# A change to a kernel

A Trainium2 kernel in raw Bass. Each change is traced through the code before it is run; then its result is given, and at the end why.

## The inputs

From the reference program:

~~~python
D_MODEL = 1024
BATCH = 1
SEQ = 256
DEPTH = 2
DEC_BATCH = 8
DEC_SEQ = 4
PAST_LEN = 1024
PAGE_SIZE = 128
N_HEADS_A = 8
HEAD_DIM_A = 64
MOBA_BLOCK = 256
MOBA_TOPK = 3
Q_CHUNK = 16
N_HEADS_R = 4
KEY_DIM_R = 128
VAL_DIM_R = 128
RET_CHUNK = 128
D_FF = 2816
EPS = 1e-6
NEG_INF = -1e30
W_A = N_HEADS_A * HEAD_DIM_A
W_RK = N_HEADS_R * KEY_DIM_R
W_RV = N_HEADS_R * VAL_DIM_R
SPLITS = (W_A, W_A, W_A, W_RK, W_RK, W_RV, W_RV, D_MODEL, D_MODEL)
D_IN = W_A * 3 + W_RK * 2 + W_RV * 2 + D_MODEL * 2
kernel_name = 'moba_retention_macaron_decode_step'
_drawn_inputs = setup_inputs
def setup_inputs(seed: int = 0) -> dict:
    key = jax.random.key(seed)
    ks = jax.random.split(key, 32)
    f32 = jnp.float32
    n_pages = PAST_LEN // PAGE_SIZE
    n_used = DEC_BATCH * n_pages
    n_pool = n_used + max(1, n_used // 4)
    def nrm(k, shape, scale):
        return jax.random.normal(k, shape, f32) * scale
    def gain(k, shape):
        return 1.0 + 0.05 * jax.random.normal(k, shape, f32)
    perm = jax.random.permutation(ks[5], n_pool).astype(jnp.int32)
    return {
        'x_prompt': nrm(ks[0], (BATCH, SEQ, D_MODEL), 1.0),
        'x_sample': nrm(ks[1], (DEC_BATCH, DEC_SEQ, D_MODEL), 1.0),
        'cache_k': nrm(ks[2], (DEPTH, n_pool, PAGE_SIZE, N_HEADS_A, HEAD_DIM_A), 1.0),
        'cache_v': nrm(ks[3], (DEPTH, n_pool, PAGE_SIZE, N_HEADS_A, HEAD_DIM_A), 1.0),
        'state_ret': nrm(ks[4], (DEPTH, DEC_BATCH, N_HEADS_R, KEY_DIM_R, VAL_DIM_R), 1.0),
        'page_table': perm[:n_used].reshape(DEC_BATCH, n_pages),
        'g_ffn1': gain(ks[6], (DEPTH, D_MODEL)),
        'w1_ffn1': nrm(ks[7], (DEPTH, D_MODEL, D_FF), D_MODEL ** -0.5),
        'w3_ffn1': nrm(ks[8], (DEPTH, D_MODEL, D_FF), D_MODEL ** -0.5),
        'w2_ffn1': nrm(ks[9], (DEPTH, D_FF, D_MODEL), D_FF ** -0.5),
        'g_mix': gain(ks[10], (DEPTH, D_MODEL)),
        'w_in': nrm(ks[11], (DEPTH, D_MODEL, D_IN), D_MODEL ** -0.5),
        'g_q': gain(ks[12], (DEPTH, HEAD_DIM_A)),
        'g_k': gain(ks[13], (DEPTH, HEAD_DIM_A)),
        'gn_gain': gain(ks[14], (DEPTH, W_RV)),
        'gn_bias': nrm(ks[15], (DEPTH, W_RV), 0.02),
        'w_pa': nrm(ks[16], (DEPTH, W_A, D_MODEL), W_A ** -0.5),
        'w_pr': nrm(ks[17], (DEPTH, W_RV, D_MODEL), W_RV ** -0.5),
        'w_o': nrm(ks[18], (DEPTH, D_MODEL, D_MODEL), D_MODEL ** -0.5),
        'g_ffn2': gain(ks[19], (DEPTH, D_MODEL)),
        'w1_ffn2': nrm(ks[20], (DEPTH, D_MODEL, D_FF), D_MODEL ** -0.5),
        'w3_ffn2': nrm(ks[21], (DEPTH, D_MODEL, D_FF), D_MODEL ** -0.5),
        'w2_ffn2': nrm(ks[22], (DEPTH, D_FF, D_MODEL), D_FF ** -0.5),
    }
def setup_inputs(seed=0):
    import zlib
    import numpy as np
    out = dict(_drawn_inputs(seed))
    spreads = {}
    factors = {'gn_bias': 6.427, 'g_q': 2.889}
    for name, (base, spread) in spreads.items():
        noise = np.random.default_rng([zlib.crc32(name.encode()), seed]).standard_normal(out[name].shape)
        drawn = base * np.exp(spread * noise) if base else spread * noise
        out[name] = __import__('jax').numpy.asarray(drawn.astype(out[name].dtype))
    for name, factor in factors.items():
        out[name] = (out[name] * factor).astype(out[name].dtype)
    return out
~~~

## The kernel

This version passes the check below. Parts that the changes do not touch are left out, as marked.

~~~python
from contextlib import ExitStack
import math
import numpy as np
import concourse.bass as bass
from concourse import mybir
F32 = mybir.dt.float32
F32R = mybir.dt.float32r
I32 = mybir.dt.int32
ALU = mybir.AluOpType
ACT = mybir.ActivationFunctionType
AX = mybir.AxisListType.X
ds = bass.ds
P = 128
D_MODEL, D_FF, DEPTH = 1024, 2816, 2
SEQ, DEC_BATCH, DEC_SEQ = 256, 8, 4
TS = DEC_BATCH * DEC_SEQ
T = SEQ + TS
PAST, PAGE, N_POOL = 1024, 128, 80
N_PAGES = PAST // PAGE
H_A, D_A = 8, 64
H_R, D_R = 4, 128
EPS = 1e-6
NEG = -1e30
SCALE_A = D_A ** -0.5
KC = D_MODEL // P
# ... lines 26 to 29 left out
DP = D_MODEL // CW
F_PARTS = ((0, 8), (8, 15), (15, 22))
# ... lines 32 to 36 left out
PROJ = ZIN + Z_SLABS
WO = PROJ + 2 * DP
# ... lines 39 to 42 left out
ZQ, ZK, ZV, ZQR, ZKR, ZVR, TOK, ZGR, ZGA, ZN = 0, 4, 8, 12, 16, 20, 24, 40, 44, 52
# ... lines 44 to 55 left out
def slope(h):
    return 2.0 ** (-8.0 * (h + 1.0) / H_A)
def log_decay(h):
    return math.log(1.0 - 2.0 ** (-5.0 - h))
def constants():
# ... lines 61 to 70 left out
    s8 = np.array([8.0 * slope(x) for x in h])
# ... lines 72 to 94 left out
    def __init__(self, sem, per_layer, credit=0, step=1):
        self.sem, self.per_layer, self.credit, self.step = sem, per_layer, credit, step
    def after(self, layer, n):
        return (layer * self.per_layer + (n + self.credit)) * self.step
def trunk(nc, x_prompt, x_sample, cache_k, cache_v, state_ret, page_table, g_ffn1, w1_ffn1, w3_ffn1, w2_ffn1,
# ... lines 100 to 102 left out
    with ctx:
        def sb(name, shape, dt=F32):
            return ctx.enter_context(nc.sbuf_tensor(name, shape, dt))
# ... lines 106 to 111 stand in the diff
        w_hi = sb("w_hi", [P, 2, SLAB], F32R)
        w_lo = sb("w_lo", [P, 2, SLAB], F32R)
# ... lines 114 to 117 left out
        pages = sb("pages", [1, DEC_BATCH * N_PAGES], I32)
# ... lines 119 to 136 left out
        kd_tok = over("kd_tok", [P, 3, 512], F32, TOK * chunk + 6144)
        vr_tok = over("vr_tok", [P, 3, 512], F32, TOK * chunk + 12288)
# ... lines 139 to 142 left out
        mg_hi = over("mg_hi", [P, KC, T], F32R, TOK * chunk)
        mg_lo = over("mg_lo", [P, KC, T], F32R, (TOK + KC) * chunk)
        stage = over("stage", [P, 3, D_MODEL], F32, 0)
        k_tok = o_all[:, :, :, :].rearrange("p a c t -> p (a c t)")[:, 0:1536].rearrange("p (t n) -> p t n", t=3)
        oT, orT = o_all[:, 0], o_all[:, 1]
        wk = work[:, :, :].rearrange("p a n -> p (a n)")
        squares = wk[:, 0:KC * T].rearrange("p (c t) -> p c t", c=KC)
        pair_flat = pair_buf[:, :, :, :, :].rearrange("p a b c t -> p (a b c t)")
        qk_squares = pair_flat.rearrange("p (c t) -> p c t", c=8)
        squares_r = pair_flat[:, 0:4 * T].rearrange("p (c t) -> p c t", c=4)
        state_p = pair_flat[:, 4 * T:4 * T + 512].rearrange("p (h e) -> p h e", h=H_R)
        S = attn_s[:, :].rearrange("p (g k) -> p g k", g=2)
        state = attn_s[:, 0:2048].rearrange("p (a b e) -> p a b e", a=2, b=8)
        kT = work[:, :, :].rearrange("p s (j n) -> p s j n", j=4)
# ... lines 157 to 168 stand in the diff
        ident, ones, heads = cst("ident"), cst("ones"), cst("heads")
        ps = ctx.enter_context(nc.psum_tensor("ps", [P, 8, 512], F32))
# ... lines 171 to 180 left out
        x_done = signal("x_done", 3 * DP, 4)
# ... lines 182 to 187 left out
        h_done = signal("h_done", 12)
# ... lines 189 to 195 left out
        kv_stored = signal("kv_stored", 4, 0, 16)
        state_loaded = [signal(f"state_loaded{s}", 2, 0, 16) for s in range(2)]
        state_stored = [signal(f"state_stored{s}", 2, 0, 16) for s in range(2)]
# ... lines 199 to 204 stand in the diff
        gn_mean, gn_cen, gn_sq, gn_var, gn_ln, gn_rstd = (signal(n) for n in ("gn_mean", "gn_cen", "gn_sq", "gn_var", "gn_ln", "gn_rstd"))
# ... lines 206 to 211 stand in the diff
        kv_used = signal("kv_used", 64, 4)
        kt_act = signal("kt_act", 32, 1)
        kt_dve = signal("kt_dve", 32, 1)
        pv_evac, pv_tr, pv_out = signal("pv_evac", 2), signal("pv_tr", 2), signal("pv_out", 2)
# ... lines 216 to 221 left out
        proj_read = signal("proj_read", DP, 2)
        merged = signal("merged", DP)
        mg_hi_done = signal("mg_hi_done", DP)
        mg_done = signal("mg_done", DP)
# ... lines 226 to 241 left out
        def _(sp):
            def load(layer, pair, slot, src, chunks, col):
                sp.wait_ge(split_done.sem, split_done.after(layer, 0) - 1 + (pair * 2 + slot))
                k0, k1 = chunks
                n = k1 - k0
                dst = raw[:, slot, 0:n * CW].rearrange("p (k f) -> p k f", k=n)
                sp.dma_start(dst, src[ds(layer, 1), :, k0:k1, ds(col, CW)].rearrange("l p k f -> p (l k) f"))\
                    .then_inc(raw_loaded[slot].sem, 16)
            with sp.Fori(0, DEPTH) as layer:
# ... lines 251 to 266 left out
                def load_state(h):
                    src = state_ret[ds(layer, 1), :, h, :, :].rearrange("l b d e -> d (l b) e")
# ... lines 269 to 332 left out
        def _(act):
# ... lines 334 to 350 left out
            with act.Fori(0, DEPTH) as layer:
# ... lines 352 to 420 left out
                def unit_step(g, i, s):
                    hi(i + (ZIN // 2 + 2 + 4 * g + s), 1 - s)
                    act.wait_ge(sc_done.sem, sc_done.after(layer, 8 * g + s - 1) + i * 2)
                    for half in range(2):
                        act.wait_ge(kv_used.sem, kv_used.after(layer, 16 * g + 2 * s + half + 1) + i * 4)
                        act.activation(kT[:, s, 2 * half, :], ps[:, 4, :], ACT.Copy).then_inc(kt_act.sem, 1)
# ... lines 427 to 431 left out
                for tr, bank, tok in ((0, 0, v_tok), (1, 4, vr_tok), (3, 4, k_tok)):
                    act.wait_ge(tr_done.sem, tr_done.after(layer, tr + 1))
                    act.activation(tok[:, 0:2, :], ps[:, bank:bank + 2, :], ACT.Copy)
                    act.activation(tok[0:TS, 2, :], ps[0:TS, bank + 2, :], ACT.Copy).then_inc(tok_act.sem, 1)
# ... lines 436 to 438 left out
                def sample_exp(g):
                    act.wait_ge(sm_bias.sem, sm_bias.after(layer, g + 1))
                    for n in range(5):
                        cols = slice(256 * n, min(256 * n + 256, PAST + TS))
                        last = act.activation(S[:, g, cols], S[:, g, cols], ACT.Exp, bias=small[:, g, 8 + n:9 + n],
                                              scale=SCALE_A, accum_out=small[:, g, 16 + n:17 + n])
                    last.then_inc(sm_exp.sem, 1)
                def sample_transposed(g):
                    act.wait_ge(sm_tr.sem, sm_tr.after(layer, g + 1))
                    act.activation(probT[:, g].rearrange("p n r -> p (n r)").rearrange("p (a m) -> p a m", a=2),
                                   ps[:, 4:6, :], ACT.Copy).then_inc(sm_tr_act.sem, 1)
# ... lines 450 to 459 left out
                hi_slab(PROJ + 1, 4)
                def heads_out(g):
# ... lines 462 to 485 stand in the diff
                        hi_, tile = i % 4, i // 4
                        cols = slice(0, P) if tile == 0 else slice(P, 3 * P)
                        last = act.activation(prob_p[hb][:, hi_, cols], prob_p[hb][:, hi_, cols], ACT.Exp,
                                              bias=mx[:, 8 * hb + i:8 * hb + i + 1],
                                              scale=SCALE_A, accum_out=small[:, hb, i:i + 1])
                    last.then_inc(pp_exp.sem, 1)
                def prompt_out(hb):
# ... lines 493 to 507 stand in the diff
                prompt_out(0)
# ... lines 509 to 514 stand in the diff
                def merge_hi(i):
                    act.wait_ge(merged.sem, merged.after(layer, i + 1))
                    act.activation(mg_hi[:, 2 * i:2 * i + 2, :], hid_f[:, i % 2], ACT.Copy).then_inc(mg_hi_done.sem, 1)
                for i in range(1, DP):
                    hi_slab(PROJ + 2 * i, 4)
                    hi_slab(PROJ + 2 * i + 1, 4)
                    if i > 1:
# ... lines 522 to 529 stand in the diff
                rms(2, 1, G_FFN2)
                rms(2, 2, G_FFN2)
# ... lines 532 to 536 left out
            for t in range(3):
                rows = P if t < 2 else TS
                act.activation(stage[0:rows, t, 0:512], ps[0:rows, 2 * t, :], ACT.Copy).then_inc(last_act.sem, 1)
        @block.tensor
        def _(pe):
# ... lines 542 to 546 left out
            for c in range(KC):
                for t in range(3):
                    rows = P if t < 2 else TS
# ... lines 550 to 571 stand in the diff
                    last.then_inc(rms_sum.sem, 1)
                def ffn(f, r, first_up, first_down):
                    def up_pair(i, buf):
# ... lines 575 to 577 left out
                        for s in range(2):
                            slab(i + first_up // 2, s, 4 * buf + 2 * s, h_hi, h_lo, 0, KC)
                    pe.wait_ge(up_read.sem, up_read.after(layer, f * UP_PAIRS - 1))
                    first_slab(r, first_up // 2)
                    slab(first_up // 2, 1, 2, h_hi, h_lo, 0, KC)
# ... lines 583 to 585 left out
                    with pe.Fori(0, DP // 2) as t:
                        for n in range(6):
                            k0, k1 = F_PARTS[n % 3]
                            bank = 4 + 2 * (n // 3)
                            if n % 3 == 0:
                                pe.wait_ge(x_done.sem, x_done.after(layer, (0, 2 * DP)[f] + n // 3 - 1) + t * 2)
# ... lines 592 to 611 left out
                def unit_step(g, i, s):
                    def transposes(half):
                        pe.wait_ge(kt_act.sem, kt_act.after(layer, 16 * g + 2 * s + half) + i * 4)
# ... lines 615 to 646 left out
                def token_major(zc, bank):
                    for c in range(4):
                        for t in range(3):
                            rows = P if t < 2 else TS
# ... lines 651 to 672 left out
                def transpose_probs(g):
# ... lines 674 to 676 left out
                    pe.transpose(ps[0:TS, 6, 0:P], S[:, g, PAST:PAST + TS], ident).then_inc(sm_tr.sem, 1)
# ... lines 678 to 681 left out
                for s in range(2):
                    z_free(GR1 + s)
                    slab((ZIN + GR1) // 2, s, 2 * s, h_hi, h_lo, 0, KC)
# ... lines 685 to 687 left out
                def value_units(g, first, last_):
                    if first == 0:
# ... lines 690 to 696 stand in the diff
                        for j in range(4):
                            rows = slice(32 * j, 32 * j + 32)
                            last = pe.matmul(ps[rows, 7, :], probT[:, g, n, rows], kv[:, n % 2, j, :],
                                             start=False, stop=n == N_PAGES - 1, skip_group_check=True)
                            if j % 2:
# ... lines 702 to 711 stand in the diff
                        pe.wait_ge(ret_in.sem, ret_in.after(layer, h))
                    else:
                        pe.wait_ge(z_done.sem, z_done.after(layer, Z_SLABS))
                    kr, qr = z[:, ZKR + h, :], z[:, ZQR + h, :]
# ... lines 716 to 723 stand in the diff
                    cols = slice(h * D_R, (h + 1) * D_R)
# ... lines 725 to 768 stand in the diff
                    else:
                        pe.wait_ge(pp_tr_act.sem, pp_tr_act.after(layer, hb))
                        pe.wait_ge(pp_tr_dve.sem, pp_tr_dve.after(layer, hb))
# ... lines 772 to 816 stand in the diff
                rows = P if t < 2 else TS
                for c in range(KC):
                    last = pe.transpose(ps[0:rows, 2 * t + c // 4, (c % 4) * P:(c % 4 + 1) * P], xT[:, c, t * P:t * P + rows], ident)
            last.then_inc(last_tr.sem, 1)
        @block.vector
        def _(dve):
# ... lines 823 to 830 left out
            dve.sem_inc(proj_read.sem, 2)
# ... lines 832 to 836 left out
            for c in range(0, KC, 2):
                dve.tensor_copy(xT[:, c:c + 2, :], ps[:, c:c + 2, 0:T]).then_inc(x_done.sem, 1)
            dve.wait_ge(gains_done.sem, 1)
            with dve.Fori(0, DEPTH) as layer:
# ... lines 841 to 845 left out
                def lo(pair, slot, chunks=KC):
                    dve.wait_ge(hi_done.sem, hi_done.after(layer, 2 * pair + slot + 1))
# ... lines 848 to 850 left out
                def lo_slab(n, chunks=KC):
                    lo(n // 2, n % 2, chunks)
                def x_add(i, slab_n, bank, factor):
                    dve.wait_ge(slab_used.sem, slab_used.after(layer, slab_n + 1))
                    dve.scalar_tensor_tensor(xT[:, 2 * i:2 * i + 2, :], ps[:, bank:bank + 2, 0:T], factor,
                                             xT[:, 2 * i:2 * i + 2, :], ALU.mult, ALU.add).then_inc(x_done.sem, 1)
# ... lines 857 to 965 left out
                for t in range(3):
                    rows = P if t < 2 else TS
# ... lines 968 to 972 left out
                dve.tensor_tensor(S[:, :, PAST:PAST + TS], ps[:, 7, 0:2 * TS].rearrange("p (g t) -> p g t", g=2),
                                  cst("newb").rearrange("p (g t) -> p g t", g=2), ALU.add).then_inc(new_read.sem, 1)
# ... lines 975 to 977 left out
                def sample_bias(g):
# ... lines 979 to 992 left out
                    dve.tensor_scalar(sg[:, 8:13], drop, sg[:, 39:40], None, ALU.add).then_inc(sm_bias.sem, 1)
                def sample_norm(g):
# ... lines 995 to 998 left out
                    dve.tensor_scalar(S[:, g, :], S[:, g, :], sg[:, 23:24], None, ALU.mult).then_inc(sm_norm.sem, 1)
                def sample_transposed(g):
                    dve.wait_ge(sm_tr.sem, sm_tr.after(layer, g + 1))
                    dve.tensor_copy(probT_new[:, g, :], ps[0:TS, 6, 0:P]).then_inc(sm_tr_dve.sem, 1)
# ... lines 1003 to 1007 left out
                lo_slab(ZIN + GR1 + 1)
# ... lines 1009 to 1011 left out
                lo_slab(PROJ, 4)
                z_copy(GR1 + 1, z_place(GR1 + 1), 1)
                sample_transposed(1)
# ... lines 1015 to 1029 stand in the diff
                    dve.scalar_tensor_tensor(st, st, math.exp(log_decay(h) * DEC_SEQ), ps[:, 3:5, :], ALU.mult, ALU.add)\
                       .then_inc(ret_dve.sem, 1)
                def values_out(g):
                    dve.wait_ge(kv_used.sem, kv_used.after(layer, 48 + 16 * g))
# ... lines 1034 to 1056 stand in the diff
                    link(dve.tensor_reduce(m[:, 4:8], prob_p[hb][:, :, P:384], AX, ALU.max))
                    dve.tensor_scalar(m, m, -SCALE_A, None, ALU.mult).then_inc(pp_max.sem, 1)
                def prompt_norm(hb):
# ... lines 1060 to 1062 left out
                    dve.tensor_tensor(prob_p[hb][:, :, 0:P], prob_p[hb][:, :, 0:P], m[:, 0:4].unsqueeze(2).to_broadcast([P, 4, P]), ALU.mult)
                    dve.tensor_tensor(prob_p[hb][:, :, P:384], prob_p[hb][:, :, P:384], m[:, 4:8].unsqueeze(2).to_broadcast([P, 4, 2 * P]), ALU.mult)\
                       .then_inc(pp_norm.sem, 1)
                def prompt_transposed(hb):
                    dve.wait_ge(pp_tr.sem, pp_tr.after(layer, hb + 1))
# ... lines 1068 to 1099 stand in the diff
                        dve.wait_ge(mg_done.sem, mg_done.after(layer, i - 1))
                    r = z_place(Z_SLABS - DP + i)
                    dve.tensor_tensor(silu[:, i % 2], z[:, r:r + 2, :], ps[:, bank:bank + 2, 0:T], ALU.mult)
                    a = ZGA + 2 * i
                    dve.tensor_tensor(hid_f[:, i % 2], z[:, a:a + 2, :], ps[:, bank + 2:bank + 4, 0:T], ALU.mult).then_inc(proj_read.sem, 1)
                    dve.wait_ge(proj_read.sem, proj_read.after(layer, i + 1))
                    dve.tensor_tensor(hid_f[:, i % 2], hid_f[:, i % 2], silu[:, i % 2], ALU.add).then_inc(merged.sem, 1)
                def merge_lo(i):
                    dve.wait_ge(mg_hi_done.sem, mg_hi_done.after(layer, i + 1))
                    dve.tensor_tensor(mg_lo[:, 2 * i:2 * i + 2, :], hid_f[:, i % 2], mg_hi[:, 2 * i:2 * i + 2, :].bitcast(F32), ALU.subtract)\
                       .then_inc(mg_done.sem, 1)
                for i in range(1, DP):
                    lo_slab(PROJ + 2 * i, 4)
                    merge(i - 1)
                    lo_slab(PROJ + 2 * i + 1, 4)
                    if i > 1:
# ... lines 1116 to 1134 stand in the diff
                assert links[0] == LINKS, links
            dve.wait_ge(last_tr.sem, 1)
            for t in range(3):
                rows = P if t < 2 else TS
                dve.tensor_copy(stage[0:rows, t, 512:1024], ps[0:rows, 2 * t + 1, :]).then_inc(last_dve.sem, 1)
# ... lines 1140 to 1142 left out
_OUTS = [(1, SEQ, D_MODEL), (DEC_BATCH, DEC_SEQ, D_MODEL), (DEPTH, 1, SEQ, H_A, D_A), (DEPTH, 1, SEQ, H_A, D_A),
         (DEPTH, 1, H_R, D_R, D_R), (DEPTH, DEC_BATCH, DEC_SEQ, H_A, D_A), (DEPTH, DEC_BATCH, DEC_SEQ, H_A, D_A),
# ... lines 1145 to 1156 left out
~~~

## The check

Each version is built for the chip and then run in the instruction-level simulator with its race detector on. The run must end, and the outputs must be finite and agree with the reference within bounds. A version can fail by a data race, a semaphore race, a deadlock, NaN or inf, wrong values, a read of memory that it has not written, or a refusal by the build. The simulator fills memory that was never written with NaN and refuses most reads of bytes that still belong to an earlier tile. The race detector takes semaphore waits and drains, with what follows from them, as order. Queue order serves between TensorE's matmuls and transposes, except in the row-tile case below; on another engine it does not order a compute instruction's write after an earlier compute instruction's read, whatever the distance. It also counts as data races, when nothing orders them, two engines on one PSUM bank and 32-partition quadrant, reads included; two matmuls from different row tiles of one tiling mode into one bank and quadrant; and two Pool instructions in which different Q7 cores both read or both write the same 16 partitions, the cores being counted from each operand's start partition. A wait on an engine's compute instruction covers its earlier compute instructions. Most reads of SBUF or PSUM bytes last written under another tensor's name are refused, padding included.

## Change 1, to the kernel above

~~~diff
--- before.py
+++ after.py
@@ -106,6 +106,7 @@
         def signal(name, per_layer=1, credit=0, step=1):
             return Signal(ctx.enter_context(nc.semaphore(name)), per_layer, credit, step)
         xT = sb("xT", [P, KC, T])
+        h_at = nc.sbuf_base
         h_hi = sb("h_hi", [P, KC, T], F32R)
         h_lo = sb("h_lo", [P, KC, T], F32R)
         raw = sb("raw", [P, 2, SLAB])
@@ -157,12 +158,13 @@
         probT = wk[:, 0:2048].rearrange("p (g n r) -> p g n r", g=2, n=N_PAGES)
         probT_new = wk[0:TS, 2048:2304].rearrange("p (g r) -> p g r", g=2)
         v_masked = wk[0:TS, 2304:3328].rearrange("p (b e) -> p b e", b=8)
-        inner = wk[:, 3328:3712]
-        inner_s = wk[0:TS, 3712:3744]
-        q_dec = wk[:, 3744:3776]
-        prob_p = [v.rearrange("p (h k) -> p h k", h=4) for v in (wk[:, 0:1536], pair_flat[:, 0:1536])]
-        probT_p = wk[:, 1536:3072].rearrange("p (h k) -> p h k", h=4)
-        o_sample = oT[:, 0:2, 0:256]
+        probT_p = wk[:, 2304:3840].rearrange("p (h k) -> p h k", h=4)
+        h_free = nc.alloc_sbuf_tensor_at("h_free", [P, 2, KC * T], F32, offset=h_at)
+        prob_p = [h_free[:, n, 0:1536].rearrange("p (h k) -> p h k", h=4) for n in range(2)]
+        inner = [h_free[:, n, 1536:1920] for n in range(2)]
+        inner_s = [h_free[0:TS, n, 1920:1952] for n in range(2)]
+        q_dec = [h_free[:, n, 1952:1984] for n in range(2)]
+        o_sample = kd_tok[:, 0, :]
         def cst(name, lo=0, hi=None):
             at, n = C_AT[name]
             return const[:, at + lo:at + (n if hi is None else hi)]
@@ -199,6 +201,9 @@
         state_p_stored = signal("state_p_stored", 1, 0, 16)
         inner_done = signal("inner_done", H_R)
         ret_in = signal("ret_in", H_R)
+        ret_o = signal("ret_o", H_R)
+        ret_masked = signal("ret_masked", H_R)
+        ret_o_read = signal("ret_o_read", H_R)
         ret_out = signal("ret_out", H_R)
         ret_act = signal("ret_act", H_R)
         ret_dve = signal("ret_dve", H_R)
@@ -206,6 +211,7 @@
         gr_silu, or_done, or_hi_done, or_lo_done = (signal(n) for n in ("gr_silu", "or_done", "or_hi_done", "or_lo_done"))
         pp_scores, pp_max, pp_exp, pp_norm, pp_tr, pp_tr_act, pp_tr_dve, pp_out, pp_read = (
             signal(n, 2) for n in ("pp_scores", "pp_max", "pp_exp", "pp_norm", "pp_tr", "pp_tr_act", "pp_tr_dve", "pp_out", "pp_read"))
+        pp_even = signal("pp_even", 2)
         pp_biased = signal("pp_biased", 2)
         new_scores, new_read = signal("new_scores"), signal("new_read")
         kv_loaded = [signal(f"kv_loaded{s}", 16, 0, 64) for s in range(2)]
@@ -462,24 +468,24 @@
                     act.wait_ge(pv_tr.sem, pv_tr.after(layer, g + 1))
                     for half in range(2):
                         rows = slice(64 * half, 64 * half + 64)
-                        src = ps[rows, 5, :].rearrange("p (c j h q) -> p c j h q", c=4, j=4, q=4)[:, :, :, half, :]
+                        src = ps[rows, 7, :].rearrange("p (c j h q) -> p c j h q", c=4, j=4, q=4)[:, :, :, half, :]
                         last = act.activation(oT[rows, :, SEQ + 16 * g:SEQ + 16 * g + 16].rearrange("p c (j q) -> p c j q", j=4),
                                               src, ACT.Copy)
                     last.then_inc(pv_out.sem, 1)
                 act.wait_ge(kv_stored.sem, kv_stored.after(layer, 4))
                 for h in range(H_R):
+                    act.wait_ge(ret_o.sem, ret_o.after(layer, h + 1))
+                    act.activation(orT[:, h, :], ps[:, 1, 0:T], ACT.Copy).then_inc(ret_o_read.sem, 1)
                     act.wait_ge(ret_out.sem, ret_out.after(layer, h + 1))
-                    act.activation(orT[:, h, :], ps[:, 1, 0:T], ACT.Copy)
                     act.activation(state_p[:, h, :], ps[:, 2, 0:P], ACT.Copy).then_inc(ret_act.sem, 1)
                     if h == 0:
                         act.wait_ge(z_done.sem, z_done.after(layer, 18))
                         act.activation(z[:, ZGA:ZGA + KC, :], z[:, ZGA:ZGA + KC, :], ACT.Sigmoid).then_inc(gates_done.sem, 1)
                     if h == 1:
-                        heads_out(0)
                         act.wait_ge(z_done.sem, z_done.after(layer, Z_SLABS))
                         act.activation(z[:, ZV:ZV + 4, :], z[:, ZV:ZV + 4, :], ACT.Sigmoid)
                         act.activation(z[:, ZVR:ZVR + 4, :], z[:, ZVR:ZVR + 4, :], ACT.Sigmoid).then_inc(gates_done.sem, 1)
-                heads_out(1)
+                heads_out(0)
                 def prompt_exp(hb):
                     act.wait_ge(pp_max.sem, pp_max.after(layer, hb + 1))
                     for i in range(8):
@@ -493,15 +499,15 @@
                     act.wait_ge(pp_tr.sem, pp_tr.after(layer, hb + 1))
                     if hb:
                         act.wait_ge(pp_out.sem, pp_out.after(layer, hb))
-                    act.activation(probT_p[:, :, :].rearrange("p h k -> p (h k)")[:, 0:512], ps[:, 4, :], ACT.Copy).then_inc(pp_tr_act.sem, 1)
+                    act.activation(probT_p[:, :, :].rearrange("p h k -> p (h k)")[:, 0:512], ps[:, 0, :], ACT.Copy).then_inc(pp_tr_act.sem, 1)
                     act.wait_ge(pp_out.sem, pp_out.after(layer, hb + 1))
-                    act.activation(oT[:, 2 * hb:2 * hb + 2, 0:SEQ], ps[:, 7, :].rearrange("p (c t) -> p c t", c=2), ACT.Copy)\
+                    act.activation(oT[:, 2 * hb:2 * hb + 2, 0:SEQ], ps[:, 3, :].rearrange("p (c t) -> p c t", c=2), ACT.Copy)\
                        .then_inc(pp_read.sem, 1)
+                prompt_exp(0)
                 act.wait_ge(gn_cen.sem, gn_cen.after(layer, 1))
                 act.activation(squares_r, orT, ACT.Square).then_inc(gn_sq.sem, 1)
-                prompt_exp(0)
                 act.wait_ge(gn_var.sem, gn_var.after(layer, 1))
-                act.activation(squares_r, ps[:, 4:8, 0:T], ACT.Ln, bias=eps_col, scale=1.0 / D_R).then_inc(gn_ln.sem, 1)
+                act.activation(squares_r, ps[:, 0:4, 0:T], ACT.Ln, bias=eps_col, scale=1.0 / D_R).then_inc(gn_ln.sem, 1)
                 act.wait_ge(gn_ln.sem, gn_ln.after(layer, 1))
                 act.activation(squares_r, squares_r, ACT.Exp, scale=-0.5).then_inc(gn_rstd.sem, 1)
                 prompt_exp(1)
@@ -509,6 +515,7 @@
                 act.wait_ge(or_done.sem, or_done.after(layer, 1))
                 act.activation(or_hi[:, :, :], orT, ACT.Copy).then_inc(or_hi_done.sem, 1)
                 prompt_out(1)
+                heads_out(1)
                 act.wait_ge(pp_read.sem, pp_read.after(layer, 2))
                 act.wait_ge(pv_out.sem, pv_out.after(layer, 2))
                 act.activation(oa_hi[:, :, :], oT, ACT.Copy).then_inc(oa_hi_done.sem, 1)
@@ -522,8 +529,8 @@
                         merge_hi(i - 2)
                 merge_hi(DP - 2)
                 hi_slab(WO)
+                merge_hi(DP - 1)
                 hi_slab(WO + 1)
-                merge_hi(DP - 1)
                 hi_slab(WO + 2)
                 rms(2, 0, G_FFN2)
                 hi_slab(WO + 3)
@@ -550,22 +557,22 @@
                     pe.transpose(ps[:, c, t * P:t * P + rows], stage[0:rows, t, c * P:(c + 1) * P], ident[0:rows, 0:rows])
             pe.transpose(ps[:, 0, 300:300 + DEPTH * GL], gain_rows[:, :], ident[0:DEPTH * GL, 0:DEPTH * GL]).then_inc(first_tr.sem, 1)
             with pe.Fori(0, DEPTH) as layer:
-                def half_slab(pair, slot, t, bank, hi, lo, k0, n, start=True, stop=True, first_of=None):
+                def half_slab(pair, slot, t, bank, hi, lo, k0, n, start=True, stop=True, chunks=None):
                     if t == 0:
                         pe.wait_ge(split_done.sem, split_done.after(layer, 2 * pair + slot + 1))
                     for k in range(n):
-                        if first_of is not None and t == 0 and k % 2 == 0:
-                            pe.wait_ge(h_done.sem, h_done.after(layer, 4 * first_of + k // 2 + 1))
+                        if chunks and t == 0 and k % 2 == 0:
+                            pe.wait_ge(chunks[0].sem, chunks[0].after(layer, chunks[1] + k // 2 + 1))
                         cols = slice(k * CW + t * P, k * CW + t * P + P)
                         last = triple(ps[:, bank + t, 0:T], w_hi[:, slot, cols], w_lo[:, slot, cols],
                                       hi[:, k0 + k, :], lo[:, k0 + k, :], start and k == 0, stop and k == n - 1)
                     if t == 1:
                         last.then_inc(slab_used.sem, 1)
-                def slab(pair, slot, bank, hi, lo, k0, n, start=True, stop=True, first_of=None):
+                def slab(pair, slot, bank, hi, lo, k0, n, start=True, stop=True, chunks=None):
                     for t in range(2):
-                        half_slab(pair, slot, t, bank, hi, lo, k0, n, start, stop, first_of)
+                        half_slab(pair, slot, t, bank, hi, lo, k0, n, start, stop, chunks)
                 def first_slab(r, pair):
-                    slab(pair, 0, 0, h_hi, h_lo, 0, KC, first_of=r)
+                    slab(pair, 0, 0, h_hi, h_lo, 0, KC, chunks=(h_done, 4 * r))
                     pe.wait_ge(rms_acc.sem, rms_acc.after(layer, r + 1))
                     for c in range(2):
                         last = pe.matmul(ps[:, 4, 0:T], ones, squares[:, c, :], start=c == 0, stop=c == 1)
@@ -690,7 +697,7 @@
                         pe.wait_ge(sm_tr_act.sem, sm_tr_act.after(layer, g + 1))
                         pe.wait_ge(sm_tr_dve.sem, sm_tr_dve.after(layer, g + 1))
                         if g:
-                            pe.wait_ge(pv_evac.sem, pv_evac.after(layer, g))
+                            pe.wait_ge(pv_out.sem, pv_out.after(layer, g))
                         pe.matmul(ps[:, 7, :], probT_new[:, g, :], v_tok[0:TS, 2, :], start=True, stop=False, skip_group_check=True)
                     for n in range(first, last_):
                         pe.wait_ge(kv_loaded[n % 2].sem, kv_loaded[n % 2].after(layer, 0) + (8 + 4 * g + n // 2 + 1) * 64)
@@ -702,10 +709,8 @@
                                 last.then_inc(kv_used.sem, 1)
                 def values_transposed(g):
                     pe.wait_ge(pv_evac.sem, pv_evac.after(layer, g + 1))
-                    if g:
-                        pe.wait_ge(pv_out.sem, pv_out.after(layer, g))
                     for c in range(4):
-                        last = pe.transpose(ps[:, 5, c * (P - 8):c * (P - 8) + P], o_sample[:, c // 2, c % 2 * P:(c % 2 + 1) * P], ident)
+                        last = pe.transpose(ps[:, 7, c * (P - 8):c * (P - 8) + P], o_sample[:, c * P:(c + 1) * P], ident)
                     last.then_inc(pv_tr.sem, 1)
                 def ret_inner(h):
                     if h:
@@ -716,8 +721,23 @@
                     pe.matmul(ps[:, 0, 0:256], kr[:, 0:P], qr[:, 0:SEQ], start=True, stop=True)
                     pe.matmul(ps[:, 0, 256:384], kr[:, P:SEQ], qr[:, P:SEQ], start=True, stop=True)
                     pe.matmul(ps[0:TS, 0, 384:384 + TS], kr[:, SEQ:T], qr[:, SEQ:T], start=True, stop=True).then_inc(inner_done.sem, 1)
-                def ret_main(h):
+                def ret_outputs(h):
                     pe.wait_ge(ret_in.sem, ret_in.after(layer, h + 1))
+                    if h:
+                        pe.wait_ge(ret_o_read.sem, ret_o_read.after(layer, h))
+                    cols = slice(h * D_R, (h + 1) * D_R)
+                    inn, inn_s, qd = inner[h % 2], inner_s[h % 2], q_dec[h % 2]
+                    pe.matmul(ps[:, 1, 0:P], vr_tok[:, 0, cols], inn[:, 0:P], start=True, stop=True)
+                    pe.matmul(ps[:, 1, P:SEQ], vr_tok[:, 0, cols], inn[:, P:SEQ], start=True, stop=False)
+                    pe.matmul(ps[:, 1, P:SEQ], vr_tok[:, 1, cols], inn[:, SEQ:384], start=False, stop=True)
+                    pe.matmul(ps[:, 1, SEQ:T], vr_tok[0:TS, 2, cols], inn_s, start=True, stop=True, skip_group_check=True)
+                    pe.wait_ge(state_loaded[h % 2].sem, state_loaded[h % 2].after(layer, h // 2 + 1))
+                    for b in range(DEC_BATCH):
+                        last = pe.matmul(ps[:, 1, SEQ + 4 * b:SEQ + 4 * b + 4], state[:, h % 2, b, :], qd[:, 4 * b:4 * b + 4],
+                                         start=False, stop=True, skip_group_check=True)
+                    last.then_inc(ret_o.sem, 1)
+                def ret_states(h):
+                    pe.wait_ge(ret_masked.sem, ret_masked.after(layer, h + 1))
                     if h:
                         pe.wait_ge(ret_act.sem, ret_act.after(layer, h))
                         pe.wait_ge(ret_dve.sem, ret_dve.after(layer, h))
@@ -725,44 +745,38 @@
                     for t in range(2):
                         pe.matmul(ps[:, 2, 0:P], kd_tok[:, t, cols], vr_tok[:, t, cols], start=t == 0, stop=t == 1)
                     for n in range(2):
-                        pe.matmul(ps[:, 3 + n, :], kd_tok[0:TS, 2, cols], v_masked[:, 4 * n:4 * n + 4, :], start=True, stop=True)
-                    pe.matmul(ps[:, 1, 0:P], vr_tok[:, 0, cols], inner[:, 0:P], start=True, stop=True)
-                    pe.matmul(ps[:, 1, P:SEQ], vr_tok[:, 0, cols], inner[:, P:SEQ], start=True, stop=False)
-                    pe.matmul(ps[:, 1, P:SEQ], vr_tok[:, 1, cols], inner[:, SEQ:384], start=False, stop=True)
-                    pe.matmul(ps[:, 1, SEQ:T], vr_tok[0:TS, 2, cols], inner_s, start=True, stop=True, skip_group_check=True)
-                    pe.wait_ge(state_loaded[h % 2].sem, state_loaded[h % 2].after(layer, h // 2 + 1))
-                    for b in range(DEC_BATCH):
-                        last = pe.matmul(ps[:, 1, SEQ + 4 * b:SEQ + 4 * b + 4], state[:, h % 2, b, :], q_dec[:, 4 * b:4 * b + 4],
-                                         start=False, stop=True, skip_group_check=True)
+                        last = pe.matmul(ps[:, 3 + n, :], kd_tok[0:TS, 2, cols], v_masked[:, 4 * n:4 * n + 4, :], start=True, stop=True)
                     last.then_inc(ret_out.sem, 1)
                 ret_inner(0)
-                value_units(0, 0, 4)
-                ret_main(0)
-                ret_inner(1)
-                value_units(0, 4, 8)
-                ret_main(1)
-                ret_inner(2)
-                values_transposed(0)
-                value_units(1, 0, 4)
-                ret_main(2)
-                ret_inner(3)
-                value_units(1, 4, 8)
-                ret_main(3)
-                values_transposed(1)
+                value_units(0, 0, 1)
+                for h in range(H_R):
+                    value_units(0, 2 * h + 1, 2 * h + 2)
+                    if h + 1 < H_R:
+                        ret_inner(h + 1)
+                    ret_outputs(h)
+                    if h + 1 < H_R:
+                        value_units(0, 2 * h + 2, 2 * h + 3)
+                    ret_states(h)
+                def score_pieces(i):
+                    return ps[:, 6, i * P:(i + 1) * P], ps[:, 4 + i % 2, i // 2 * SEQ:(i // 2 + 1) * SEQ]
                 def prompt_scores(hb):
                     if hb == 0:
-                        pe.wait_ge(ret_act.sem, ret_act.after(layer, H_R))
                         pe.wait_ge(ret_dve.sem, ret_dve.after(layer, H_R))
                     else:
                         pe.wait_ge(pp_biased.sem, pp_biased.after(layer, hb))
-                    for i in range(4):
+                    for i in (0, 2, 1, 3):
                         h = 4 * hb + i
                         rows = slice(64 * (h % 2), 64 * (h % 2) + 64)
                         q, k = z[rows, ZQ + h // 2, :], z[rows, ZK + h // 2, :]
-                        pe.matmul(ps[:, i, 0:P], q[:, 0:P], k[:, 0:P], start=True, stop=True)
-                        last = pe.matmul(ps[:, i, P:384], q[:, P:SEQ], k[:, 0:SEQ], start=True, stop=True)
+                        near, far = score_pieces(i)
+                        if i == 1:
+                            pe.wait_ge(pp_even.sem, pp_even.after(layer, hb + 1))
+                        last = pe.matmul(near, q[:, 0:P], k[:, 0:P], start=True, stop=True)
+                        if i == 2:
+                            last.then_inc(pp_even.sem, 1)
+                        last = pe.matmul(far, q[:, P:SEQ], k[:, 0:SEQ], start=True, stop=True)
                     last.then_inc(pp_scores.sem, 1)
-                def prompt_out(hb):
+                def prompt_probs(hb):
                     pe.wait_ge(pp_norm.sem, pp_norm.after(layer, hb + 1))
                     if hb == 0:
                         pe.wait_ge(gn_ln.sem, gn_ln.after(layer, 1))
@@ -772,45 +786,57 @@
                     for i in range(4):
                         for t in range(3):
                             n = 3 * i + t
-                            last = pe.transpose(ps[:, 4 + n // 4, n % 4 * P:(n % 4 + 1) * P], prob_p[hb][:, i, t * P:(t + 1) * P], ident)
+                            last = pe.transpose(ps[:, n // 4, n % 4 * P:(n % 4 + 1) * P], prob_p[hb][:, i, t * P:(t + 1) * P], ident)
                     last.then_inc(pp_tr.sem, 1)
+                def prompt_out(hb):
                     pe.wait_ge(pp_tr_act.sem, pp_tr_act.after(layer, hb + 1))
                     pe.wait_ge(pp_tr_dve.sem, pp_tr_dve.after(layer, hb + 1))
                     if hb:
                         pe.wait_ge(pp_read.sem, pp_read.after(layer, hb))
                     for i in range(4):
                         h = 4 * hb + i
-                        out = ps[64 * (i % 2):64 * (i % 2) + 64, 7, (i // 2) * SEQ:(i // 2 + 1) * SEQ]
+                        out = ps[64 * (i % 2):64 * (i % 2) + 64, 3, (i // 2) * SEQ:(i // 2 + 1) * SEQ]
                         cols = slice(h * D_A, (h + 1) * D_A)
                         pe.matmul(out[:, 0:P], v_tok[:, 0, cols], probT_p[:, i, 0:P], start=True, stop=True)
                         pe.matmul(out[:, P:SEQ], v_tok[:, 0, cols], probT_p[:, i, P:SEQ], start=True, stop=False)
                         last = pe.matmul(out[:, P:SEQ], v_tok[:, 1, cols], probT_p[:, i, SEQ:384], start=False, stop=True)
                     last.then_inc(pp_out.sem, 1)
                 prompt_scores(0)
-                pe.wait_ge(pv_out.sem, pv_out.after(layer, 2))
+                values_transposed(0)
+                pe.wait_ge(ret_act.sem, ret_act.after(layer, H_R))
                 for h in range(H_R):
-                    last = pe.matmul(ps[:, 4 + h, 0:T], ones, orT[:, h, :], start=True, stop=True)
+                    last = pe.matmul(ps[:, h, 0:T], ones, orT[:, h, :], start=True, stop=True)
                 last.then_inc(gn_mean.sem, 1)
+                value_units(1, 0, 2)
+                prompt_scores(1)
                 pe.wait_ge(gn_sq.sem, gn_sq.after(layer, 1))
                 for h in range(H_R):
-                    last = pe.matmul(ps[:, 4 + h, 0:T], ones, squares_r[:, h, :], start=True, stop=True)
+                    last = pe.matmul(ps[:, h, 0:T], ones, squares_r[:, h, :], start=True, stop=True)
                 last.then_inc(gn_var.sem, 1)
-                prompt_scores(1)
+                value_units(1, 2, 4)
+                prompt_probs(0)
+                value_units(1, 4, 6)
                 prompt_out(0)
+                prompt_probs(1)
+                value_units(1, 6, 8)
                 prompt_out(1)
-                pe.wait_ge(pp_biased.sem, pp_biased.after(layer, 2))
+                values_transposed(1)
                 for i in range(DP):
-                    bank = 4 * (i % 2)
+                    bank = 4 * (1 - i % 2)
                     pe.wait_ge(proj_read.sem, proj_read.after(layer, i - 1))
+                    if i == 0:
+                        pe.wait_ge(pp_biased.sem, pp_biased.after(layer, 2))
                     pe.wait_ge(or_lo_done.sem, or_lo_done.after(layer, 1))
                     slab(PROJ // 2 + i, 0, bank, or_hi, or_lo, 0, 4)
                     pe.wait_ge(oa_lo_done.sem, oa_lo_done.after(layer, 1))
                     slab(PROJ // 2 + i, 1, bank + 2, oa_hi, oa_lo, 0, 4)
-                with pe.Fori(0, DP // 2) as i:
-                    for s in range(2):
-                        pe.wait_ge(mg_done.sem, mg_done.after(layer, DP))
-                        pe.wait_ge(x_done.sem, x_done.after(layer, DP + s - 1) + i * 2)
-                        slab(i + WO // 2, s, 2 * s, mg_hi, mg_lo, 0, KC)
+                for i in range(DP):
+                    if i < 2:
+                        pe.wait_ge(proj_read.sem, proj_read.after(layer, DP - 1))
+                    else:
+                        pe.wait_ge(x_done.sem, x_done.after(layer, DP + i - 1))
+                    for t in range(2):
+                        half_slab(WO // 2 + i // 2, i % 2, t, 4 + 2 * (i % 2), mg_hi, mg_lo, 0, KC, chunks=(mg_done, 0) if i == 0 else None)
                 ffn(1, 2, UP2, DOWN2)
             pe.wait_ge(x_done.sem, x_done.after(DEPTH - 1, 3 * DP))
             for t in range(3):
@@ -1015,15 +1041,19 @@
                 lo_slab(PROJ + 1, 4)
                 def ret_operands(h):
                     dve.wait_ge(inner_done.sem, inner_done.after(layer, h + 1))
+                    if h > 1:
+                        dve.wait_ge(ret_o.sem, ret_o.after(layer, h - 1))
+                    inn, inn_s = inner[h % 2], inner_s[h % 2]
+                    decay = cst("decay", h * SEQ, (h + 1) * SEQ)
+                    dve.tensor_tensor(inn[:, 0:SEQ], ps[:, 0, 0:SEQ], decay, ALU.mult)
+                    dve.tensor_tensor(inn[:, SEQ:384], ps[:, 0, SEQ:384], decay[:, 0:P], ALU.mult)
+                    dve.tensor_tensor(inn_s, ps[0:TS, 0, 384:384 + TS], cst("sdecay", h * TS, (h + 1) * TS)[0:TS, :], ALU.mult)
+                    dve.tensor_tensor(q_dec[h % 2], z[:, ZQR + h, SEQ:T], cst("qdecay", h * TS, (h + 1) * TS), ALU.mult).then_inc(ret_in.sem, 1)
+                def ret_mask(h):
                     if h:
                         dve.wait_ge(ret_out.sem, ret_out.after(layer, h))
-                    decay = cst("decay", h * SEQ, (h + 1) * SEQ)
-                    dve.tensor_tensor(inner[:, 0:SEQ], ps[:, 0, 0:SEQ], decay, ALU.mult)
-                    dve.tensor_tensor(inner[:, SEQ:384], ps[:, 0, SEQ:384], decay[:, 0:P], ALU.mult)
-                    dve.tensor_tensor(inner_s, ps[0:TS, 0, 384:384 + TS], cst("sdecay", h * TS, (h + 1) * TS)[0:TS, :], ALU.mult)
-                    dve.tensor_tensor(q_dec, z[:, ZQR + h, SEQ:T], cst("qdecay", h * TS, (h + 1) * TS), ALU.mult)
                     dve.tensor_tensor(v_masked, vr_tok[0:TS, 2:3, h * D_R:(h + 1) * D_R].to_broadcast([TS, DEC_BATCH, D_R]),
-                                      cst("batch")[0:TS, :].unsqueeze(2).to_broadcast([TS, DEC_BATCH, D_R]), ALU.mult).then_inc(ret_in.sem, 1)
+                                      cst("batch")[0:TS, :].unsqueeze(2).to_broadcast([TS, DEC_BATCH, D_R]), ALU.mult).then_inc(ret_masked.sem, 1)
                 def ret_state(h):
                     dve.wait_ge(ret_out.sem, ret_out.after(layer, h + 1))
                     st = state[:, h % 2].rearrange("p b e -> p (b e)").rearrange("p (n m) -> p n m", n=2)
@@ -1034,23 +1064,24 @@
                     if g:
                         dve.wait_ge(pv_tr.sem, pv_tr.after(layer, g))
                     else:
-                        dve.wait_ge(kv_stored.sem, kv_stored.after(layer, 4))
-                    dve.tensor_copy(o_sample, ps[:, 7, :].rearrange("p (c t) -> p c t", c=2)).then_inc(pv_evac.sem, 1)
+                        dve.wait_ge(ret_out.sem, ret_out.after(layer, H_R))
+                    dve.tensor_copy(o_sample, ps[:, 7, :]).then_inc(pv_evac.sem, 1)
                 ret_operands(0)
-                for h in range(H_R):
-                    if h + 1 < H_R:
-                        ret_operands(h + 1)
-                    ret_state(h)
-                    if h == 0:
-                        values_out(0)
-                    if h == 2:
-                        values_out(1)
+                ret_mask(0)
+                for h in range(1, H_R):
+                    ret_operands(h)
+                    ret_state(h - 1)
+                    ret_mask(h)
+                ret_state(H_R - 1)
+                values_out(0)
                 def prompt_bias(hb):
                     dve.wait_ge(pp_scores.sem, pp_scores.after(layer, hb + 1))
                     m = mx[:, 8 * hb:8 * hb + 8]
                     for i in range(4):
-                        last = dve.scalar_tensor_tensor(prob_p[hb][:, i, :], cst("causal"), 8.0 * slope(4 * hb + i), ps[:, i, 0:384],
-                                                        ALU.mult, ALU.add)
+                        s8 = 8.0 * slope(4 * hb + i)
+                        near, far = ps[:, 6, i * P:(i + 1) * P], ps[:, 4 + i % 2, i // 2 * SEQ:(i // 2 + 1) * SEQ]
+                        dve.scalar_tensor_tensor(prob_p[hb][:, i, 0:P], cst("causal", 0, P), s8, near, ALU.mult, ALU.add)
+                        last = dve.scalar_tensor_tensor(prob_p[hb][:, i, P:384], cst("causal", P), s8, far, ALU.mult, ALU.add)
                     last.then_inc(pp_biased.sem, 1)
                     dve.wait_ge(pp_biased.sem, pp_biased.after(layer, hb + 1))
                     dve.tensor_reduce(m[:, 0:4], prob_p[hb][:, :, 0:P], AX, ALU.max)
@@ -1068,32 +1099,32 @@
                     if hb:
                         dve.wait_ge(pp_out.sem, pp_out.after(layer, hb))
                     dve.tensor_copy(probT_p[:, :, :].rearrange("p h k -> p (h k)")[:, 512:1536].rearrange("p (a n) -> p a n", a=2),
-                                    ps[:, 5:7, :]).then_inc(pp_tr_dve.sem, 1)
+                                    ps[:, 1:3, :]).then_inc(pp_tr_dve.sem, 1)
                 prompt_bias(0)
                 dve.wait_ge(gn_mean.sem, gn_mean.after(layer, 1))
-                dve.scalar_tensor_tensor(orT, ps[:, 4:8, 0:T], -1.0 / D_R, orT, ALU.mult, ALU.add).then_inc(gn_cen.sem, 1)
+                dve.scalar_tensor_tensor(orT, ps[:, 0:4, 0:T], -1.0 / D_R, orT, ALU.mult, ALU.add).then_inc(gn_cen.sem, 1)
                 prompt_norm(0)
+                prompt_bias(1)
                 dve.wait_ge(gn_cen.sem, gn_cen.after(layer, 1))
                 dve.wait_ge(gn_rstd.sem, gn_rstd.after(layer, 1))
                 link(dve.tensor_tensor(orT, orT, squares_r, ALU.mult))
-                dve.wait_ge(state_p_stored.sem, state_p_stored.after(layer, 1))
-                prompt_bias(1)
                 for h in range(H_R):
                     last = dve.tensor_scalar(orT[:, h, :], orT[:, h, :], gain[:, G_GN + h:G_GN + h + 1], gain[:, G_GB + h:G_GB + h + 1],
                                              ALU.mult, ALU.add)
+                prompt_transposed(0)
                 link(last)
-                prompt_transposed(0)
                 dve.wait_ge(gr_silu.sem, gr_silu.after(layer, 1))
                 dve.tensor_tensor(orT, orT, z[:, ZGR:ZGR + 4, :], ALU.mult).then_inc(or_done.sem, 1)
                 prompt_norm(1)
+                prompt_transposed(1)
                 dve.wait_ge(or_hi_done.sem, or_hi_done.after(layer, 1))
                 dve.wait_ge(or_done.sem, or_done.after(layer, 1))
                 dve.tensor_tensor(or_lo[:, :, :], orT, or_hi[:, :, :].bitcast(F32), ALU.subtract).then_inc(or_lo_done.sem, 1)
-                prompt_transposed(1)
+                values_out(1)
                 dve.wait_ge(oa_hi_done.sem, oa_hi_done.after(layer, 1))
                 dve.tensor_tensor(oa_lo[:, :, :], oT, oa_hi[:, :, :].bitcast(F32), ALU.subtract).then_inc(oa_lo_done.sem, 1)
                 def merge(i):
-                    bank = 4 * (i % 2)
+                    bank = 4 * (1 - i % 2)
                     dve.wait_ge(slab_used.sem, slab_used.after(layer, PROJ + 2 * i + 2))
                     dve.wait_ge(gates_done.sem, gates_done.after(layer, 2))
                     if i > 1:
@@ -1116,19 +1147,19 @@
                         merge_lo(i - 2)
                 merge_lo(DP - 2)
                 lo_slab(WO)
-                lo_slab(WO + 1)
                 merge(DP - 1)
                 merge_lo(DP - 1)
+                lo_slab(WO + 1)
                 lo_slab(WO + 2)
-                x_add(0, WO, 0, 1.0)
+                x_add(0, WO, 4, 1.0)
                 rms(2, 0, G_FFN2)
                 lo_slab(WO + 3)
-                x_add(1, WO + 1, 2, 1.0)
+                x_add(1, WO + 1, 6, 1.0)
                 rms(2, 1, G_FFN2)
-                x_add(2, WO + 2, 0, 1.0)
+                x_add(2, WO + 2, 4, 1.0)
                 rms(2, 2, G_FFN2)
                 lo_slab(UP2)
-                x_add(3, WO + 3, 2, 1.0)
+                x_add(3, WO + 3, 6, 1.0)
                 rms(2, 3, G_FFN2)
                 lo_slab(UP2 + 1)
                 ffn(1, 2, UP2, DOWN2, None)
~~~

### Trace

1. Hunks in order.
- Tensors: `h_at` is taken before `h_hi`, and `h_free` [P,2,KC*T] is laid at it. `prob_p`, `inner`, `inner_s`, `q_dec` move there, in two copies. `probT_p` moves to `wk[:,2304:3840]`, and `o_sample` to `kd_tok[:,0,:]`.
- Signals: `ret_o`, `ret_masked`, `ret_o_read`, `pp_even`.
- ACT: bank 5 becomes 7, 4 becomes 0, 7 becomes 3. The group norm uses banks 0:4, `heads_out` moves, and `merge_hi(DP-1)` comes before `hi_slab(WO+1)`.
- PE: `chunks` replaces `first_of`, `ret_main` is split, values of g=1 come later, scores use banks 4 to 6, PROJ banks are swapped, and WO is unrolled on banks 4 to 7.
- DVE: matching order. `dve.wait_ge(state_p_stored.sem, ...)` is removed. `values_out(0)` waits on `ret_out` in place of `kv_stored`.

2. Does `h_free` fit over `h_hi` and `h_lo`? KC*T = 8*288 = 2304 words, 9216 bytes each, and two of them match. The highest column used is 1984. The first write is `ret_operands(0)`, which waits on `inner_done` 1. The PE issues that after the GR1 slabs, so the reads of `h_hi` are complete. Every read of `h_free` follows a write under that name. `rms(2,...)` rewrites `h_hi` after `slab_used` of WO, issued after all probability transposes. Space is not added.

3. `wk` ranges: `probT` 0:2048, `probT_new` 2048:2304, `v_masked` 2304:3328, `probT_p` 2304:3840. `work` holds 2*4*512 = 4096 words. Can `probT_p` strike `v_masked`? Its last reader is `ret_states(3)`. The PE waits on `ret_act` H_R before the mean, and the probability transposes come later still, so it is free. `probT` for g=1 is no longer overlapped.

4. Retention by hand.
- h=0: `ret_inner(0)`, DVE writes `inner[0]`, `ret_in`=1. The PE issues `ret_inner(1)` (waits `ret_in` 1) and `ret_outputs(0)`; `ret_masked`=1 lets `ret_states(0)` go.
- h=2: `ret_operands(2)` waits `ret_o` 1, so the reads of `inner[0]` are over.
- h=3 waits `ret_o` 2.
- Bank 1: `ret_outputs(h)` waits `ret_o_read` h.
- Banks 2 to 4: `ret_act` h and `ret_dve` h.
- `v_masked`: `ret_mask(h)` waits `ret_out` h.
- The state written by `ret_state(h)` follows `ret_out` h+1, later than the PE reads of it.
- Value units: 0; then 1,2; 3,4; 5,6; 7. All eight are covered.

5. Prompt scores use different row tiles for even and odd heads. Bank 6 takes 0 and 2, then `pe.wait_ge(pp_even.sem, ...)`, then 1 and 3. The increment sits on the near matmul of i=2, the last even write to bank 6. Bank 4 holds only even heads and bank 5 only odd ones. For hb=1, `pp_biased` 1 covers the DVE reads. No conflict of row tiles arises.

6. Bank 7 sequence: g=0 sums, `values_out(0)` reads, `pv_evac`, transposes into bank 7, the ACT read, `pv_out` 1, then g=1 starts behind `pv_out.after(layer, g)`. `kd_tok` is overwritten after `ret_out` H_R, behind all four `ret_states`. For g=1, `pv_tr` 1 guards it.

7. Banks 0 to 3: the mean follows `ret_act` 4 and `ret_dve` 4; the variance follows `gn_sq`, which follows `gn_cen`; the transposes follow `gn_ln`. Bank 3 for hb=1 waits `pp_read` 1. PROJ i=0 uses 4 to 7: `pp_biased` 2 covers 4 to 6, and `oa_lo_done` covers 7 through `pv_out` 2. PROJ i=1 uses 0 to 3, after `pp_tr_act` 2, `pp_tr_dve` 2 and `pp_read` 2.

8. WO i=0 and 1 wait `proj_read.after(layer, 3)`, hence merge(2), the last reader of 4 to 7. i=0 takes `mg_done` 1 to 4. i=2 waits `x_done` DP+1 and i=3 DP+2, matching `x_add(0)` and `x_add(1)`. `ffn(1)` on bank 0 comes after merge(3) through `mg_done` 4. `merge_lo(3)` precedes `lo_slab(WO+1)`, so `hi_slab(WO+2)`, which needs WO used, forms no cycle.

9. Cross-engine cycle in the prompt part? ACT `heads_out(0)` needs `pv_tr` 1; the PE gives it after `prompt_scores(0)` and `pv_evac` 1, which the DVE gives before `prompt_bias(0)`. `prompt_bias(1)` needs scores(1), issued before the PE waits for `gn_sq`. `prompt_exp(1)` needs `pp_max` 2, given before `gn_rstd` is awaited. `prompt_transposed(1)` needs probs(1), behind `pp_norm` 2. These all advance. The queue that issues the page loads is left out. If it is shared with `load_state(2)` behind g=1 pages, the later g=1 values would hang; the printed lines do not tell.

10. The removed wait on `state_p_stored`: what did it protect? `state_p` is `pair_flat` words 1152:1664. The old `prob_p[1]` took 0:1536 and overlapped it; the new one does not. `squares_r` ends at 1152. Is another writer behind it? `pair_buf` has axes a, b, c, t and 8*T = 2304 words. `silu[:, i % 2]` and `hid_f[:, i % 2]` each yield [P,2,T], 4*T words per tensor, together exactly the 2304 words. Their definitions are left out, but the sizes fit `pair_buf[:, 0]` and `pair_buf[:, 1]`, which puts `hid_f` at 1152:2304, over `state_p`.

11. Under that layout, merge(0) writes `hid_f[:, 0]`, words 1152:1728. Its printed waits before that write are `slab_used` PROJ+2 and `gates_done` 2; the one on `mg_done` is only for i>1. Neither follows the completion of the DMA that reads `state_p`. `slab_used` goes back to `ret_act` 4, which lets the store be issued, not finish. The Trainium skill's page on DMA says only the full semaphore count tells that a transfer is done. The one printed wait on it was the deleted line; SP could still hold a wait before a later load, but its lines are left out.

12. Other moved reads: `link(last)` after `prompt_transposed(0)` still waits on the last `tensor_scalar` before the `or_done` multiply. `kv_stored` is still awaited by ACT before `orT` and `oT` are written over `k_tok`.

13. Weighing: banks, new signals and the `h_free` overlay all close. Ranked first is the unordered pair of the `state_p` store's read and the DVE write of `hid_f` in merge(0), present on every schedule if the inferred alias holds. The hang over page loads is second and weaker. The forecast is a data race, with doubt resting on the unseen definition of `hid_f` and unseen SP waits.

Verdict before the run: it fails with a data race (chance of passing: 42 in 100).

### Result

The version passed the check.

## Why change 1 passed

A near version failed with a data race:

~~~text
PsumBankConflict: PSUM bank conflict (core 0): PE WRITE(ps) and the earlier PE WRITE(ps) both use PSUM bank 6, partitions 0-31, and nothing orders them: the earlier instruction is PE instruction #3397 and engine PE is only synchronized with PE instructions through #3396. PSUM collision: two Tensor Engine matmuls from different row tiles (stationary operands at SBUF partitions 0 and 64, tiling mode 64x128) write the same PSUM bank quadrant (partitions 0-127 and 0-127) without ordering. The PE array runs different row tiles of one tiling mode concurrently; on trn2 this is NRT error 1004 (PSUM_COLLISION) at 4 or more fp32 columns per matmul and silently wrong sums at 1-2 columns.
[cut]
~~~

From that version to this one (the hunks that bear on the fault; 2 others are left out):

~~~diff
--- before.py
+++ after.py
@@ -212,4 +212,5 @@
         pp_scores, pp_max, pp_exp, pp_norm, pp_tr, pp_tr_act, pp_tr_dve, pp_out, pp_read = (
             signal(n, 2) for n in ("pp_scores", "pp_max", "pp_exp", "pp_norm", "pp_tr", "pp_tr_act", "pp_tr_dve", "pp_out", "pp_read"))
+        pp_even = signal("pp_even", 2)
         pp_biased = signal("pp_biased", 2)
         new_scores, new_read = signal("new_scores"), signal("new_read")
@@ -758,5 +759,5 @@
                     ret_states(h)
                 def score_pieces(i):
-                    return ps[:, 6, i * P:(i + 1) * P], ps[:, 4 + i // 2, i % 2 * SEQ:(i % 2 + 1) * SEQ]
+                    return ps[:, 6, i * P:(i + 1) * P], ps[:, 4 + i % 2, i // 2 * SEQ:(i // 2 + 1) * SEQ]
                 def prompt_scores(hb):
                     if hb == 0:
@@ -764,10 +765,14 @@
                     else:
                         pe.wait_ge(pp_biased.sem, pp_biased.after(layer, hb))
-                    for i in range(4):
+                    for i in (0, 2, 1, 3):
                         h = 4 * hb + i
                         rows = slice(64 * (h % 2), 64 * (h % 2) + 64)
                         q, k = z[rows, ZQ + h // 2, :], z[rows, ZK + h // 2, :]
                         near, far = score_pieces(i)
-                        pe.matmul(near, q[:, 0:P], k[:, 0:P], start=True, stop=True)
+                        if i == 1:
+                            pe.wait_ge(pp_even.sem, pp_even.after(layer, hb + 1))
+                        last = pe.matmul(near, q[:, 0:P], k[:, 0:P], start=True, stop=True)
+                        if i == 2:
+                            last.then_inc(pp_even.sem, 1)
                         last = pe.matmul(far, q[:, P:SEQ], k[:, 0:SEQ], start=True, stop=True)
                     last.then_inc(pp_scores.sem, 1)
@@ -1072,5 +1080,5 @@
                     for i in range(4):
                         s8 = 8.0 * slope(4 * hb + i)
-                        near, far = ps[:, 6, i * P:(i + 1) * P], ps[:, 4 + i // 2, i % 2 * SEQ:(i % 2 + 1) * SEQ]
+                        near, far = ps[:, 6, i * P:(i + 1) * P], ps[:, 4 + i % 2, i // 2 * SEQ:(i // 2 + 1) * SEQ]
                         dve.scalar_tensor_tensor(prob_p[hb][:, i, 0:P], cst("causal", 0, P), s8, near, ALU.mult, ALU.add)
                         last = dve.scalar_tensor_tensor(prob_p[hb][:, i, P:384], cst("causal", P), s8, far, ALU.mult, ALU.add)
~~~

The likeliest break is the packing of the prompt scores. Even heads read `z` from partition 0 and odd heads from 64, so they are different row tiles. All four `near` blocks now write bank 6. The rule, from the message and the Trainium skill's page on PSUM, is that different row tiles of one tiling mode may not write one bank and quadrant unordered; PE queue order does not serve there.

This version runs `for i in (0, 2, 1, 3)`. It puts `last.then_inc(pp_even.sem, 1)` on head 2's `near`, the last even write to bank 6, and waits `pp_even.after(layer, hb + 1)` before head 1. The `far` blocks need no wait: `4 + i % 2` gives even heads bank 4 and odd heads bank 5. The second half waits for `pp_biased`, after the DVE reads.

The near version ran `range(4)` with no such wait. The message names bank 6 and stationary operands at partitions 0 and 64: likely the `near` matmuls of heads 0 and 1. Its `4 + i // 2` also put an even and an odd head in each of banks 4 and 5, which would likely be reported next (not run). In the kernel before the change, `ps[:, i, 0:P]` gave each head its own bank.

On a chip. No chip run of this version is shown, and a pass in the simulator leaves that open.

The trace in hindsight. Step 5 reached the real risk and closed it correctly. The error is in steps 11 and 13. Step 10 took the sizes of `silu` and `hid_f` as placing them in `pair_buf`, although neither definition is printed. Step 11 then treated the deleted `dve.wait_ge(state_p_stored.sem, ...)` as the only printed protection of `merge(0)`, and step 13 ranked that inference above everything closed from printed lines.

The printed code gives that wait a definite use. It stood directly before `prompt_bias(1)`, whose old `prob_p[1]` was `pair_flat[:, 0:1536]` and met `state_p` (words 1152:1664) at words 1152:1536. The change moves `prob_p[1]` to `h_free`, so that need ends, as step 10 itself found. Whether `hid_f` shares those bytes, and what would then order it, the printed lines do not settle; the run reports no race there. The hang over page loads in step 9 did not occur either.

To carry over. When score blocks of heads at different start partitions are packed into one PSUM bank and quadrant, list the row tiles of one tiling mode per bank and quadrant and find a semaphore wait or an explicit drain between them. When a wait is deleted, find which overlap it guarded and whether the same change moves that buffer away.
